# A change to a kernel

A Trainium2 kernel in Tile for eight cores. Each change is traced through the code before it is run; then its result is given, and at the end why.

## The inputs

From the reference program:

~~~python
D_MODEL = 1024
BATCH = 1
SEQ = 512
DEPTH = 2
CHUNK = 64
HEAD_DIM = 64
CONV_WIDTH = 4
ROPE_THETA = 10000.0
EPS = 1e-6
N_BRANCH = 4
LRU_WIDTH = D_MODEL
LRU_BLOCKS = D_MODEL // HEAD_DIM
LRU_BLOCK = LRU_WIDTH // LRU_BLOCKS
LRU_C = 8.0
SSD_WIDTH = D_MODEL
SSD_HEAD_DIM = 64
SSD_HEADS = SSD_WIDTH // SSD_HEAD_DIM
SSD_GROUPS = 2
SSD_STATE = 128
SSD_CONV_CH = SSD_WIDTH + 2 * SSD_GROUPS * SSD_STATE
SWA_HEADS = D_MODEL // HEAD_DIM
SWA_KV_HEADS = 4
SWA_WIDTH = SWA_HEADS * HEAD_DIM
SWA_KV_WIDTH = SWA_KV_HEADS * HEAD_DIM
WINDOW = 128
WINDOW_CHUNKS = WINDOW // CHUNK
DIFF_HEADS = D_MODEL // (2 * HEAD_DIM)
DIFF_WIDTH = DIFF_HEADS * 2 * HEAD_DIM
Q_BLOCK = 128
IN_SIZES = (LRU_WIDTH, LRU_WIDTH,
            SSD_WIDTH, SSD_CONV_CH, SSD_HEADS,
            SWA_WIDTH, SWA_KV_WIDTH, SWA_KV_WIDTH, SWA_WIDTH,
            DIFF_WIDTH, DIFF_WIDTH, DIFF_WIDTH, DIFF_WIDTH,
            N_BRANCH * D_MODEL)
D_IN = sum(IN_SIZES)
~~~

The reference program's inputs, by name, type and shape, before any split over the cores:

~~~text
x: bfloat16 [1, 512, 1024]
pre_norm_g: bfloat16 [2, 1024]
w_in: bfloat16 [2, 1024, 15376]
b_merge: bfloat16 [2, 4096]
lru_conv_w: bfloat16 [2, 4, 1024]
lru_conv_b: bfloat16 [2, 1024]
lru_w_r: bfloat16 [2, 16, 64, 64]
lru_b_r: bfloat16 [2, 1024]
lru_w_i: bfloat16 [2, 16, 64, 64]
lru_b_i: bfloat16 [2, 1024]
lru_lambda: bfloat16 [2, 1024]
ssd_conv_w: bfloat16 [2, 4, 1536]
ssd_conv_b: bfloat16 [2, 1536]
ssd_dt_bias: bfloat16 [2, 16]
ssd_a_log: bfloat16 [2, 16]
ssd_d: bfloat16 [2, 16]
ssd_norm_g: bfloat16 [2, 1024]
swa_sinks: bfloat16 [2, 16]
diff_lq1: bfloat16 [2, 64]
diff_lk1: bfloat16 [2, 64]
diff_lq2: bfloat16 [2, 64]
diff_lk2: bfloat16 [2, 64]
diff_norm_g: bfloat16 [2, 128]
w_branch: bfloat16 [2, 4, 1024, 1024]
w_out: bfloat16 [2, 1024, 1024]
post_norm_g: bfloat16 [2, 1024]
~~~

## The kernel

This version passes the check below. Parts that the changes do not touch are left out, as marked.

~~~python
import math
from contextlib import ExitStack
import ml_dtypes
import numpy as np
import concourse.bass as bass
from concourse import mybir
BF = mybir.dt.bfloat16
F32 = mybir.dt.float32
ACT = mybir.ActivationFunctionType
ALU = mybir.AluOpType
AX = mybir.AxisListType
RG = [list(range(8))]
ALL = ("core_a", "core_b", "hbm")
O_XA, O_GA, O_Z, O_XS, O_B, O_C, O_DT = 0, 1024, 2048, 3072, 4096, 4352, 4608
O_QC, O_KC, O_VC, O_GC = 4624, 5648, 5904, 6160
O_QD, O_KD, O_VD, O_GD, O_MG = 7184, 8208, 9232, 10256, 11280
EPS = 1e-6
NEG = -1e30
def input_shard_spec():
    return {
        "x": (None, ALL, None),
        "lru_conv_w": (None, None, ALL),
# ... lines 23 to 35 left out
def _consts():
    bf = ml_dtypes.bfloat16
    k = np.arange(128)
    ident = np.eye(128)
# ... lines 40 to 52 left out
    vlow = (k[:, None] > k[None, :]) * 1.0
    ones = np.ones((128, 128))
# ... lines 55 to 59 left out
    cos = np.tile(np.cos(ang), (4, 1))
    sin = np.tile(np.sin(ang), (4, 1))
# ... lines 62 to 69 left out
def kernel(tc, ins, outs):
    nc = tc.nc
    V, S, G, T = nc.vector, nc.scalar, nc.gpsimd, nc.tensor
# ... lines 73 to 80 left out
    with ctx:
        cp = ctx.enter_context(tc.sbuf_pool(name="const", bufs=1))
        wp = ctx.enter_context(tc.sbuf_pool(name="wts", bufs=1))
        ap = ctx.enter_context(tc.sbuf_pool(name="acts", bufs=1))
        tp = ctx.enter_context(tc.sbuf_pool(name="tmp", bufs=3))
# ... lines 86 to 88 left out
        def after(inst, dep):
            tc.add_manual_dep(inst.ins, dep.ins.name,
                              mybir.DependencyInfo(mybir.DependencyClass.Sync, mybir.DependencyReason.DATA),
                              reason="dma pacing")
        def behind(inst, dep):
            tc.add_manual_dep(inst.ins, dep.ins.name,
                              mybir.DependencyInfo(mybir.DependencyClass.NoSync, mybir.DependencyReason.DATA),
                              reason="issue order")
        LN_EXP, SILU, EXP = "natural_log_exp_and_others", "silu_and_others", "exp_and_others"
        def mmt():
            return pp.tile([128, 512], F32, name="mm", tag="mm")
        def mxt(dt=F32, n=512):
            return pq.tile([128, n], dt, name="mx", tag="mx")
        def dma(out, in_):
            return nc.sync.dma_start(out=out, in_=in_)
        def adma(out, in_):
            return nc.scalar.dma_start(out=out, in_=in_)
        S.preload_act_table_set(LN_EXP)
        xs_tok = cp.tile([64, 1024], BF, name="xs_tok")
        dma(xs_tok[:], ins["x"][0, :, :])
        cst = cp.tile([128, const_np.shape[1]], BF, name="cst")
        dma(cst[:, 0:256], const_dram[:, 0:256])
        def C(name):
            o, n = ccols[name]
            return cst[:, o:o + n]
        ident, ones = C("ident"), C("ones")
        prow0 = cp.tile([32, 128], BF, name="prow0")
# ... lines 116 to 118 left out
        W = [{}, {}]
        w_in = ins["w_in"]
        def wsrc(l, off, n):
            return w_in[l, :, bass.ds(off, n)].rearrange("(k p) c -> p k c", p=128)
# ... lines 123 to 128 left out
        def wload(l, key):
            out = []
            if key == "tok":
                t = wp.tile([128, 8, 130], BF, name="w_tok", tag="w_tok")
                out.append(dma(t[:, :, 0:128], wsrc(l, pid * 128 + O_VD, 128)))
                out.append(dma(t[:, :, 128:130], wsrc(l, pid * 2 + O_DT, 2)))
            elif key == "bk":
                t = wp.tile([128, 8, 128], BF, name="w_bk", tag="w_bk")
                for i, off in enumerate((O_B, O_KC)):
                    src = w_in[l, :, off:off + 512].rearrange("(k p) (g c) -> p k g c", p=128, g=2)
                    for g in range(2):
                        o = (2 * i + g) * 32
                        out.append(dma(t[:, :, o:o + 32], src[:, :, g, bass.ds(pid * 32, 32)]))
            elif key == "out":
                t = wp.tile([128, 8, 1024], BF, name="w_out", tag="w_out")
                src = ins["w_out"][l, :, :].rearrange("(k p) c -> p k c", p=128)
                for k in range(0, 8, 2):
                    out.append(dma(t[:, k:k + 2, :], src[:, k:k + 2, :]))
            elif key.startswith("br"):
                t = wp.tile([128, 8, 128], BF, name="w_" + key, tag="w_" + key)
                out.append(dma(t[:], ins["w_branch"][l, int(key[2]), :, :].rearrange("(k p) c -> p k c", p=128)))
            else:
                t = wp.tile([128, 8, 128], BF, name="w_" + key, tag="w_" + key)
                out.append(dma(t[:], wsrc(l, offs[key], 128)))
            W[l][key] = t
            return out
        prows = [cp.tile([32, 128], BF, name="prow%d" % i) for i in range(3)]
# ... lines 156 to 158 left out
        def prm(issue, batch, key, n, src):
            r = nrows[batch]
            rows[key] = batch, r
            out = prows[batch][r:r + n, :]
            if len(src.shape) == 3:
                out = out[:, 0:64].rearrange("r (g c) -> r g c", g=2)
            issue(out, src)
            nrows[batch] = r + n
        scw = ins["ssd_conv_w"][:, :, :].rearrange("l j c -> (l j) c")
        scb = ins["ssd_conv_b"]
        wload(0, "bk")
        prm(dma, 0, "scw_k", 8, scw[:, 1024:1536].rearrange("r (g c) -> r g c", g=2)[:, :, bass.ds(pid * 32, 32)])
        prm(dma, 0, "scb_k", 2, scb[:, 1024:1536].rearrange("r (g c) -> r g c", g=2)[:, :, bass.ds(pid * 32, 32)])
        wload(0, "tok")
        eps_c = cp.tile([128, 1], F32, name="eps_c")
        V.memset(eps_c[:], EPS)
        tiny_c = cp.tile([128, 1], F32, name="tiny_c")
        V.memset(tiny_c[:], 1e-18)
        lnh_c = cp.tile([128, 1], F32, name="lnh_c")
        V.memset(lnh_c[:], math.log(0.5))
        one_c = cp.tile([128, 1], F32, name="one_c")
        V.memset(one_c[:], 1.0)
        xt_ps = mxt(BF, 1024)
        for t in range(8):
            T.transpose(xt_ps[:, t * 64:(t + 1) * 64], xs_tok[:, t * 128:(t + 1) * 128], ident[0:64, 0:64])
        xT = cp.tile([128, 8, 64], F32, name="xT")
        V.tensor_copy(xT[:].rearrange("p a b -> p (a b)"), xt_ps[:, 0:512])
        pre_ps = mxt(BF, 1024)
        T.transpose(pre_ps[:, 0:32], prow0[:], ident[0:32, 0:32])
        pg = cp.tile([128, 32], F32, name="pg")
        V.tensor_copy(pg[:], pre_ps[:, 0:32])
        def rstd_of(out, ssq, n):
            S.activation(out, ssq, ACT.Ln, bias=eps_c[:, 0:1], scale=1.0 / n)
            S.activation(out, out, ACT.Exp, scale=-0.5)
        def prenorm(l, x_ps=None):
            sq = tp.tile([128, 8, 64], BF, name="sqn", tag="sqn", bufs=1)
            if x_ps is None:
                V.tensor_tensor(sq[:], xT[:], xT[:], ALU.mult)
            else:
                S.activation(sq[:].rearrange("p a b -> p (a b)"), x_ps, ACT.Square)
            hx = tp.tile([128, 8, 64], F32, name="hx", tag="hx", bufs=1)
            G.tensor_tensor(hx[:], xT[:], pg[:, 8 * l:8 * l + 8].unsqueeze(2).to_broadcast([128, 8, 64]), ALU.mult)
            ss = mxt()
            for t in range(8):
                T.matmul(ss[:, 0:64], ones, sq[:, t, :], start=(t == 0), stop=(t == 7))
            rs = tp.tile([128, 64], F32, name="rsn", tag="rsn", bufs=1)
            rstd_of(rs[:], ss[:, 0:64], 1024)
            hs = tp.tile([128, 8, 64], BF, name="hs", tag="hs", bufs=1)
            gate = V.tensor_tensor(hs[:], hx[:], rs[:].unsqueeze(1).to_broadcast([128, 8, 64]), ALU.mult)
            hT = ap.tile([128, 8, 8, 64], BF, name="hT", tag="hT")
            with tc.collective(replica_groups=RG, shared_outs=[hT[:]], sems=1) as cc:
                (r,) = cc.sems
                n = cc.remote_dma_broadcast_einops(hT[:], hs[:], remote_sem=r, repeat="R p t f -> S p t R f")
                cc.wait_inc(r, n, acquire=[hT[:]])
            return hT, gate
        hT, gate = prenorm(0, xt_ps[:, 0:512])
        sc = cp.tile([128, 4, 2, 2], BF, name="sc")
        for i, key in enumerate(("ssd_dt_bias", "ssd_a_log", "ssd_d", "swa_sinks")):
            d = dma(sc[:, i], ins[key][:, :].unsqueeze(0).to_broadcast([128, 2, 2]))
            if i == 0:
                after(d, gate)
        dtb, alog = sc[:, 0], sc[:, 1]
        wload(0, "qd")
        dma(cst[:, 256:], const_dram[:, 256:])
        wload(0, "kd")
        prm(dma, 1, "lcw", 8, ins["lru_conv_w"][:, :, :].rearrange("l j c -> (l j) c"))
        for k in ("lru_conv_b", "lru_b_r", "lru_b_i", "lru_lambda", "ssd_norm_g"):
            prm(dma, 1, k, 2, ins[k][:, :])
        prm(dma, 1, "dng", 2, ins["diff_norm_g"][:, :])
        prm(dma, 1, "scw_x", 8, scw[:, bass.ds(pid * 128, 128)])
        prm(dma, 1, "scb_x", 2, scb[:, bass.ds(pid * 128, 128)])
        prm(dma, 2, "bm", 8, ins["b_merge"][:, :].rearrange("l (n d) -> (l n) d", n=4)[:, bass.ds(pid * 128, 128)])
        wload(0, "xa")
        lq = cp.tile([128, 4, 2, 64], BF, name="lq")
        for i, key in enumerate(("diff_lq1", "diff_lk1", "diff_lq2", "diff_lk2")):
            dma(lq[:, i, :, :], ins[key][:, :].unsqueeze(0).to_broadcast([128, 2, 64]))
        wload(0, "xs")
        wri = cp.tile([128, 2, 2, 128], BF, name="wri")
        V.memset(wri[:], 0.0)
        for gi, key in enumerate(("lru_w_r", "lru_w_i")):
# ... lines 239 to 242 left out
        gselt = cp.tile([128, 8], BF, name="gselt")
        dma(gselt[:], gsel_dram[bass.ds(pid, 1), :].to_broadcast([128, 8]))
        for key in ("m0", "m3", "m2"):
            wload(0, key)
        pcs = [cp.tile([128, 32], F32, name="pc%d" % i) for i in range(3)]
        def P(key, i=0, n=1):
            batch, r = rows[key]
            return pcs[batch][:, r + i:r + i + n]
        def columns(batch, dep=None):
            ps = mxt(BF, 1024)
            i = T.transpose(ps[:, 0:32], prows[batch][:], ident[0:32, 0:32])
            if dep is not None:
                behind(i, dep)
            V.tensor_copy(pcs[batch][:], ps[:, 0:32])
# ... lines 257 to 259 left out
        dg = cp.tile([128, 2, 3, 4, 128], BF, name="dg")
        def diagonals(l, which):
            for ci in which:
                key = ("scw_k", "scw_x", "lcw")[ci]
                for j in range(4):
                    V.tensor_scalar(dg[:, l, ci, j, :], ident, P(key, 4 * l + j), None, ALU.mult)
        diagonals(0, range(1))
        xpads = []
        for ci in range(3):
            t = cp.tile([128, 516], BF, name="xpad%d" % ci)
            V.memset(t[:, 0:3], 0.0)
            xpads.append(t)
        sp4 = cp.tile([128, 2], F32, name="sp4")
        nsp4 = cp.tile([128, 2], F32, name="nsp4")
        tl = cp.tile([128, 2], F32, name="tl")
        hb = cp.tile([128, 12], F32, name="hb")
        pg2 = cp.tile([128, 16], F32, name="pg2")
        V.tensor_scalar(pg2[:], pg[:, 16:32], 0.5, None, ALU.mult)
        lam_init = [0.8 - 0.6 * math.exp(-0.3 * l) for l in range(2)]
        dngc = cp.tile([128, 2], F32, name="dngc")
        nea = cp.tile([128, 2, 2], F32, name="nea")
        sinkf = cp.tile([128, 2], F32, name="sinkf")
        nsink = cp.tile([128, 2], F32, name="nsink")
        dcf = cp.tile([128, 2], F32, name="dcf")
        nlam = cp.tile([128, 2], F32, name="nlam")
# ... lines 285 to 297 left out
        def setup_a():
            S.activation(nea[:], alog, ACT.Exp)
            V.tensor_scalar(nea[:], nea[:], -1.0, None, ALU.mult)
        def setup_attention(dep):
# ... lines 302 to 306 left out
            lqp = tp.tile([128, 8, 64], F32, name="lqp", tag="hx", bufs=1)
            lsum = cp.tile([128, 2, 2], F32, name="lsum")
            for i in range(2):
                behind(V.tensor_tensor(lqp[:, 2 * i:2 * i + 2, :], lq[:, 2 * i], lq[:, 2 * i + 1], ALU.mult), dep)
            V.tensor_reduce(lsum[:].rearrange("p a b -> p (a b)"), lqp[:, 0:4, :], AX.X, ALU.add)
            S.activation(lsum[:], lsum[:], ACT.Exp)
            V.tensor_tensor(nlam[:], lsum[:, 1, :], lsum[:, 0, :], ALU.subtract)
            for l in range(2):
                V.tensor_scalar(nlam[:, l:l + 1], nlam[:, l:l + 1], -lam_init[l], None, ALU.add)
        late_loads = ["gd", "m1", "m2", "gc"]
        for l in range(2):
            next_loads = []
            def flush_loads(dep=None):
                for key in next_loads:
                    for d in wload(1, key):
                        if dep is not None:
                            after(d, dep)
                next_loads.clear()
            def proj(key, m=128):
                ps = mmt()
                w = W[l][key]
                for k in range(8):
                    T.matmul(ps[0:m, :], w[:, k, :], hT[:, k, :, :].rearrange("p r t -> p (r t)"),
                                 start=(k == 0), stop=(k == 7))
                if l == 0 and key not in late_loads:
                    next_loads.append(key)
                return ps
            def conv_in(key, ci):
                ps = proj(key)
                S.activation(xpads[ci][:, 3:515], ps[:], ACT.Copy)
            def conv(ci):
                ps = mxt()
                for j in range(4):
                    T.matmul(ps[:], dg[:, l, ci, j, :], xpads[ci][:, j:j + 512], start=(j == 0), stop=(j == 3))
                return ps
            def silu_gate(key, name):
                ps = proj(key)
                o = ap.tile([128, 512], BF, name=name, tag=name)
                S.activation(o[:], ps[:], ACT.Silu)
                return o
            gates = [None] * 4
            def merge_gate(n):
                ps = proj("m%d" % n)
                g = ap.tile([128, 512], BF, name="gate%d" % n, tag="gate%d" % n)
                S.activation(g[:], ps[:], ACT.Tanh, bias=hb[:, 4 + 4 * l + n:5 + 4 * l + n], scale=0.5)
                gates[n] = g
            Ys = [ap.tile([128, 8, 512], BF, name="Y%d" % n, tag="Y%d" % n) for n in range(4)]
            YK = ap.tile([128, 8, 512], BF, name="YK", tag="YK")
            ssa = ap.tile([128, 8, 4], F32, name="ssa", tag="ssa")
            M = ap.tile([128, 8, 64], BF, name="M", tag="M")
            block = tc.collective(replica_groups=RG, shared_outs=[Y[:] for Y in Ys] + [ssa[:], M[:], YK[:]], sems=7)
            cc = block.__enter__()
            def gather(slot, dst, src, **pattern):
                n = cc.remote_dma_broadcast_einops(dst[:], src, remote_sem=cc.sems[slot], **pattern)
                cc.wait_inc(cc.sems[slot], n, acquire=[dst[:]])
            def share(y, n):
                gather(n, Ys[n], y[:], repeat="R p f -> S p R f")
                return Ys[n]
            def rotate(name, rot_ps, base):
                o = ap.tile([128, 512], BF, name=name, tag=name)
                V.tensor_tensor(o[:], base, C("cos"), ALU.mult)
                t2 = tp.tile([128, 512], BF, name="t2", tag="t2", bufs=2)
                V.tensor_tensor(t2[:], rot_ps[:], C("sin"), ALU.mult)
                V.tensor_tensor(o[:], o[:], t2[:], ALU.add)
                return o
            def rope(key, name, scale=1.0):
                ps = proj(key)
                qb = tp.tile([128, 512], BF, name="qb", tag="qb", bufs=2)
                S.activation(qb[:], ps[:], ACT.Copy, scale=scale)
                rps = mxt()
                T.matmul(rps[:], C("rot"), qb[:], start=True, stop=True)
                return rotate(name, rps, qb[:])
            conv_in("bk", 0)
            qd = rope("qd", "qdr", scale=0.125)
            vd = ap.tile([128, 4, 128], BF, name="vd", tag="vd")
            dtr = ap.tile([128, 4, 2], F32, name="dtr", tag="dtr")
            for i in range(4):
                ps = mmt()
                for k in range(8):
                    tok_mm = T.matmul(ps[:, 0:130], hT[:, k, 2 * i:2 * i + 2, :].rearrange("p r t -> p (r t)"),
                             W[l]["tok"][:, k, :], start=(k == 0), stop=(k == 7))
                V.tensor_tensor(dtr[:, i, :], ps[:, 128:130], dtb[:, l, :], ALU.add)
                tok_cp = V.tensor_copy(vd[:, i, :], ps[:, 0:128])
            if l == 0:
                next_loads.append("tok")
                setup_a()
                columns(1, tok_mm)
                columns(2, tok_mm)
                setup_lru()
                setup_attention(tok_cp)
            k_ps = conv(0)
            bk = ap.tile([128, 512], BF, name="bk", tag="yc")
            S.activation(bk[:], k_ps[:], ACT.Identity, bias=P("scb_k", l))
            gather(6, YK, bk[:], repeat="R p f -> S p R f")
            ax = tp.tile([128, 4, 2], F32, name="ax", tag="ax", bufs=1)
# ... lines 402 to 409 left out
            dt = ap.tile([128, 4, 2], F32, name="dt", tag="dt")
            V.scalar_tensor_tensor(dt[:], dtr[:], 0.0, ax[:], ALU.max, ALU.add)
            da = tp.tile([128, 2, 4], F32, name="da", tag="da", bufs=1)
            V.tensor_tensor(da[:].rearrange("p h c -> p c h"), dt[:],
                            nea[:, l, :].unsqueeze(1).to_broadcast([128, 4, 2]), ALU.mult)
            dah = tp.tile([128, 2, 4], BF, name="dah", tag="dah", bufs=1)
            V.tensor_copy(dah[:], da[:])
            dal = tp.tile([128, 2, 4], BF, name="dal", tag="dal", bufs=1)
            V.tensor_tensor(dal[:], da[:], dah[:], ALU.subtract)
            rh = ap.tile([128, 2, 8, 128], BF, name="rh", tag="rh")
# ... lines 420 to 424 left out
            def diff_scores(i):
                w = (i + 1) * 128
                pd = []
                nm = tp.tile([128, 4], F32, name="nm", tag="nm", bufs=4)
                views = [mxt()[:, 0:w] for t in range(2)]
                for t in range(2):
                    ts_ = slice(t * 64, (t + 1) * 64)
                    T.matmul(views[t], qd[ts_, i * 128:(i + 1) * 128], kd[ts_, 0:w], start=True, stop=False)
                    T.matmul(views[t][:, w - 64:w], C("mask_l")[0:1, :], C("mask_r")[0:1, :], start=False, stop=True)
                    V.tensor_reduce(nm[:, t:t + 1], views[t], AX.X, ALU.max, negate=True)
                for t in range(2):
                    p = tp.tile([128, 512], BF, name="pd", tag="pd", bufs=4)
                    S.activation(p[:, 0:w], views[t], ACT.Exp, bias=nm[:, t:t + 1], accum_out=nm[:, 2 + t:3 + t])
                    pd.append(p)
                V.reciprocal(nm[:, 2:4], nm[:, 2:4])
                dd = [tp.tile([128, 128], BF, name="dd", tag="dd", bufs=4) for t in range(2)]
                V.tensor_scalar(dd[0][:], ident, nm[:, 2:3], None, ALU.mult)
                V.tensor_scalar(dd[1][:], ident, nm[:, 3:4], nlam[:, l:l + 1], ALU.mult, ALU.mult)
                diff_pd[i] = pd, dd
            def diff_out(i):
                w = (i + 1) * 128
                pd, dd = diff_pd.pop(i)
                aps = mxt()
                for j in range(i + 1):
                    js = slice(j * 128, (j + 1) * 128)
                    for t in range(2):
                        T.matmul(aps[:, js], pd[t][:, js], dd[t][:], start=(t == 0), stop=(t == 1))
                at = tp.tile([128, 512], BF, name="at", tag="at", bufs=2)
                V.tensor_copy(at[:, 0:w], aps[:, 0:w])
                for j in range(i + 1):
                    T.matmul(od_ps[:, i * 128:(i + 1) * 128], vd[:, j, :], at[:, j * 128:(j + 1) * 128],
                             start=(j == 0), stop=(j == i))
# ... lines 457 to 459 left out
            u = ap.tile([128, 512], BF, name="u", tag="u")
# ... lines 461 to 464 left out
            bc, ccv, kv = [ap.tile([128, 512], BF, name=n, tag=n) for n in ("bc", "ccv", "kv")]
            kraw, vraw = kv[0:64, :], kv[64:128, :]
            for i, t, n, base in ((2, kraw, 2, (pid // 2) * 2), (3, vraw, 2, (pid // 2) * 2),
                                  (0, bc[:], 4, grp * 4), (1, ccv[:], 4, grp * 4)):
                for j in range(n):
                    dma(t[j * 32:(j + 1) * 32],
                        YK[i * 32:(i + 1) * 32, bass.ds(base + j, 1), :].rearrange("p o f -> p (o f)"))
                if l == 0 and i != 2:
                    wload(0, {3: "m1", 0: "z", 1: "ga"}[i])
            if l == 0:
                for key in ("gc", "gd", "br0", "br2", "br1", "br3", "out"):
                    wload(0, key)
                flush_loads()
            else:
                for key in late_loads + ["br0", "br2", "br1", "br3", "out"]:
                    wload(1, key)
            diff_scores(2)
            diff_out(1)
            r_ps = mxt()
            T.matmul(r_ps[:], wri[:, l, 0, :], u[:], start=True, stop=True)
            tr = tp.tile([128, 512], F32, name="tr", tag="f32")
            S.activation(tr[:], r_ps[:], ACT.Tanh, bias=hb[:, l:l + 1], scale=0.5)
            i_ps = mxt()
            T.matmul(i_ps[:], wri[:, l, 1, :], u[:], start=True, stop=True)
            ti = tp.tile([128, 512], BF, name="ti", tag="ti", bufs=1)
            S.activation(ti[:], i_ps[:], ACT.Tanh, bias=hb[:, 2 + l:3 + l], scale=0.5)
            th = ap.tile([128, 512], F32, name="th", tag="th")
            S.activation(th[:], tr[:], ACT.Tanh, bias=sp4[:, l:l + 1], scale=sp4[:, l:l + 1])
            a = ap.tile([128, 512], F32, name="a", tag="a")
            S.activation(a[:], tr[:], ACT.Exp, bias=nsp4[:, l:l + 1], scale=nsp4[:, l:l + 1])
            a2 = tp.tile([128, 512], F32, name="a2", tag="f32")
            G.tensor_tensor(a2[:], a[:], a[:], ALU.mult)
            V.scalar_tensor_tensor(th[:], a2[:], 1.0, th[:], ALU.add, ALU.mult)
            iu = tp.tile([128, 512], F32, name="iu", tag="f32")
            V.scalar_tensor_tensor(iu[:], ti[:], 1.0, u[:], ALU.add, ALU.mult)
            dec = ap.tile([128, 2, 4, 128], BF, name="dec", tag="dec")
            ecs = ap.tile([128, 2, 4, 128], BF, name="ecs", tag="ecs")
            for dst, lhs in ((dec, C("vlow")), (ecs, ones)):
                for h in range(2):
                    ps = mxt()
                    for i in range(2):
                        T.matmul(ps[:], lhs, rh[:, i, 4 * h:4 * h + 4, :].rearrange("p c l -> p (c l)"),
                                 start=(i == 0), stop=(i == 1))
                    S.activation(dst[:, h].rearrange("p c l -> p (c l)"), ps[:], ACT.Exp)
            merge_gate(0)
            kr_ps, kd_ps = mxt(), mxt()
            T.matmul(kr_ps[:], C("rdup")[0:64, :], kraw, start=True, stop=True)
            T.matmul(kd_ps[:], C("idup")[0:64, :], kraw, start=True, stop=True)
            kc = rotate("kcr", kr_ps, kd_ps[:])
            merge_gate(3)
            S.preload_act_table_set(LN_EXP)
            diff_scores(3)
            diff_out(2)
            mx = tp.tile([128, 8], F32, name="mxr", tag="mxr", bufs=1)
            sps = []
            for half in range(2):
                ps = mxt()
                sps.append(ps)
                for c in range(4 * half, 4 * half + 4):
                    o = (c % 4) * 128
                    for h in range(2):
# ... lines 526 to 529 left out
                        else:
                            T.matmul(ps[hs_, o:o + 64], q, kc[hs_, c * 64:(c + 1) * 64], start=True, stop=True)
                            if c:
                                T.matmul(ps[hs_, o + 64:o + 128], q, kc[hs_, (c - 1) * 64:c * 64], start=True, stop=True)
                    if c == 0:
                        T.matmul(ps[:, 64:128], ones[0:1, :], C("mask_r")[0:1, :], start=True, stop=True)
                V.tensor_reduce(mx[:, 4 * half:4 * half + 4], ps[:].rearrange("p (c k) -> p c k", c=4), AX.X, ALU.max,
                                negate=True)
            V.tensor_scalar(mx[:], mx[:], nsink[:, l:l + 1], None, ALU.min)
            S.activation(th[:], th[:], ACT.Ln, bias=tiny_c[:, 0:1])
            S.activation(th[:], th[:], ACT.Exp, bias=lnh_c[:, 0:1], scale=0.5)
            V.tensor_tensor(iu[:], iu[:], th[:], ALU.mult)
            hh = tp.tile([128, 512], F32, name="hh", tag="f32")
            V.tensor_tensor_scan(hh[:], a[:], iu[:], 0.0, ALU.mult, ALU.add)
            diff_out(3)
            pw = ap.tile([128, 8, 128], BF, name="pw", tag="pw")
            sw = tp.tile([128, 8], F32, name="sw", tag="sw", bufs=1)
            for c in range(8):
                S.activation(pw[:, c, :], sps[c // 4][:, (c % 4) * 128:(c % 4 + 1) * 128], ACT.Exp,
                             bias=mx[:, c:c + 1], accum_out=sw[:, c:c + 1])
            es = tp.tile([128, 8], F32, name="es", tag="es", bufs=1)
# ... lines 551 to 554 left out
            v1 = ap.tile([128, 4, 64], BF, name="v1", tag="v1")
            v2 = ap.tile([128, 4, 64], BF, name="v2", tag="v2")
# ... lines 557 to 560 left out
            sqd = tp.tile([128, 512], BF, name="sqd", tag="sqg", bufs=2)
            S.activation(sqd[:], od_ps[:], ACT.Square)
            S.preload_act_table_set(SILU)
            S.activation(bc[:], bc[:], ACT.Silu)
            S.activation(ccv[:], ccv[:], ACT.Silu)
            xs_ps = conv(1)
            xsc = ap.tile([128, 512], BF, name="xsc", tag="xsc")
            S.activation(xsc[:], xs_ps[:], ACT.Silu, bias=P("scb_x", l))
            sz = silu_gate("z", "sz")
            sga = silu_gate("ga", "sga")
            ya = ap.tile([128, 512], BF, name="ya", tag="ya")
# ... lines 572 to 577 left out
            xdt = ap.tile([128, 8, 64], BF, name="xdt", tag="xdt")
            V.tensor_tensor(xdt[:], tps[:, 512:1024].rearrange("p (a b) -> p a b", b=64),
                            dt[:].rearrange("p c h -> p (c h)").unsqueeze(2).to_broadcast([128, 8, 64]), ALU.mult)
            xde = ap.tile([128, 8, 64], BF, name="xde", tag="xde")
            for h in range(2):
                V.tensor_tensor(xde[:].rearrange("p (c h) d -> p c h d", h=2)[:, :, h, :],
                                xdt[:].rearrange("p (c h) d -> p c h d", h=2)[:, :, h, :],
                                dec[:, h, :, 127:128].to_broadcast([128, 4, 64]), ALU.mult)
            bt = ap.tile([128, 4, 128], BF, name="bt", tag="bt")
            S.activation(bt[:].rearrange("p a b -> p (a b)"), tps[:, 0:512], ACT.Copy)
            cb_ps = mxt()
            for c in range(4):
                T.matmul(cb_ps[:, c * 128:(c + 1) * 128], bc[:, c * 128:(c + 1) * 128], ccv[:, c * 128:(c + 1) * 128],
                         start=True, stop=True)
            cdc = ap.tile([128, 2, 3, 128], BF, name="cdc", tag="cdc")
            for h in range(2):
                V.tensor_tensor(cdc[:, h], ccv[:, 128:512].rearrange("p (c l) -> p c l", c=3), ecs[:, h, 1:4, :], ALU.mult)
            cbm = ap.tile([128, 4, 128], BF, name="cbm", tag="cbm")
            V.tensor_tensor(cbm[:], cb_ps[:].rearrange("p (c l) -> p c l", c=4),
                            C("upper").unsqueeze(1).to_broadcast([128, 4, 128]), ALU.mult)
            mt = ap.tile([128, 2, 4, 128], BF, name="mt", tag="mt")
# ... lines 599 to 604 left out
            st = ap.tile([128, 3, 128], BF, name="st", tag="st")
# ... lines 606 to 618 left out
            yg = ap.tile([128, 512], F32, name="yg", tag="yg")
# ... lines 620 to 624 left out
            dgw = tp.tile([128, 8, 128], BF, name="dgw", tag="dgw", bufs=1)
            pT = ap.tile([128, 8, 128], BF, name="pT", tag="pT")
            for half in range(2):
# ... lines 628 to 632 left out
                S.activation(o, ps[:], ACT.Copy)
            ow_ps = mxt()
            for c in range(8):
                vv = (v1 if c % 2 else v2)[:, c // 2, :]
                for h in range(2):
                    T.matmul(ow_ps[h * 64:(h + 1) * 64, c * 64:(c + 1) * 64], vv, pT[:, c, h * 64:(h + 1) * 64],
                             start=True, stop=True)
            yc = ap.tile([128, 512], BF, name="yc", tag="yc")
            V.tensor_tensor(yc[:], ow_ps[:], sgc[:], ALU.mult)
            Y2 = share(yc, 2)
            sqg = tp.tile([128, 512], BF, name="sqg", tag="sqg", bufs=2)
            S.activation(sqg[:], yg[:], ACT.Square)
            ssp = mxt()
            for i in range(4):
                T.matmul(ssp[:, i:i + 1], sqg[:, i * 128:(i + 1) * 128], ones[:, 0:1], start=True, stop=True)
            sst = ap.tile([128, 4], F32, name="sst", tag="sst")
            V.tensor_copy(sst[:], ssp[:, 0:4])
            gather(4, ssa, sst[:], repeat="R p f -> S p R f")
            sgd = silu_gate("gd", "sgd")
            sd_ps = mxt()
            T.matmul(sd_ps[:], ones, sqd[:], start=True, stop=True)
            S.preload_act_table_set(LN_EXP)
            ssm = tp.tile([128, 8, 4], F32, name="ssm", tag="ssm", bufs=1)
            V.tensor_tensor(ssm[:], ssa[:], gselt[:].unsqueeze(2).to_broadcast([128, 8, 4]), ALU.mult)
            rsg = tp.tile([128, 4], F32, name="rsg", tag="rsg", bufs=1)
            V.tensor_reduce(rsg[:], ssm[:].rearrange("p r c -> p c r"), AX.X, ALU.add)
            rstd_of(rsg[:], rsg[:], 512)
            drs = tp.tile([128, 4, 128], BF, name="drs", tag="drs", bufs=1)
            for i in range(4):
                V.tensor_scalar(drs[:, i, :], ident, rsg[:, i:i + 1], None, ALU.mult)
            rb_ps = mxt()
            T.matmul(rb_ps[:], ones, drs[:].rearrange("p a b -> p (a b)"), start=True, stop=True)
            yb = ap.tile([128, 512], BF, name="yb", tag="yb")
            V.scalar_tensor_tensor(yb[:], yg[:], P("ssd_norm_g", l), rb_ps[:], ALU.mult, ALU.mult)
            Y1 = share(yb, 1)
            rsd = tp.tile([128, 512], F32, name="rsd", tag="rsd", bufs=1)
            rstd_of(rsd[:], sd_ps[:], 128)
            V.scalar_tensor_tensor(rsd[:], od_ps[:], dngc[:, l:l + 1], rsd[:], ALU.mult, ALU.mult)
            yd = ap.tile([128, 512], BF, name="yd", tag="yd")
            V.tensor_tensor(yd[:], rsd[:], sgd[:], ALU.mult)
            Y3 = share(yd, 3)
            S.preload_act_table_set(EXP)
            merge_gate(2)
            merge_gate(1)
            S.preload_act_table_set(LN_EXP)
            if l == 0:
                diagonals(1, range(3))
            acc = None
            for i, (n, Y) in enumerate(((0, Y0), (2, Y2), (1, Y1), (3, Y3))):
                ps = mmt()
                for k in range(8):
                    T.matmul(ps[:], W[l]["br%d" % n][:, k, :], Y[:, k, :], start=(k == 0), stop=(k == 7))
                t = tp.tile([128, 512], F32, name="mrg", tag="f32")
                V.scalar_tensor_tensor(t[:], gates[n][:], 1.0, ps[:], ALU.add, ALU.mult)
                if acc is None:
                    acc = t
                elif i < 3:
                    V.tensor_tensor(acc[:], acc[:], t[:], ALU.add)
                else:
                    mg = ap.tile([128, 512], BF, name="mg", tag="mg")
                    V.tensor_tensor(mg[:], acc[:], t[:], ALU.add)
            gather(5, M, mg[:].rearrange("p (s f) -> p s f", s=8), rearrange="R p S f -> S p R f")
            block.__exit__(None, None, None)
            o_ps = mmt()
            for d in range(8):
                for k in range(8):
                    i = T.matmul(o_ps[:, d * 64:(d + 1) * 64], W[l]["out"][:, k, d * 128:(d + 1) * 128], M[:, k, :],
                                 start=(k == 0), stop=(k == 7))
                    if l == 0 and d == 0 and k == 0:
                        flush_loads(i)
            sqo = tp.tile([128, 512], BF, name="sqo", tag="sqn", bufs=1)
            S.activation(sqo[:], o_ps[:], ACT.Square, scale=0.5)
            ss = mxt()
            for t in range(8):
                T.matmul(ss[:, 0:64], ones, sqo[:, t * 64:(t + 1) * 64], start=(t == 0), stop=(t == 7))
            rso = tp.tile([128, 64], F32, name="rso", tag="rsn", bufs=1)
            rstd_of(rso[:], ss[:, 0:64], 1024)
            ot = tp.tile([128, 8, 64], F32, name="ot", tag="hx", bufs=1)
            V.tensor_tensor(ot[:], o_ps[:].rearrange("p (a b) -> p a b", a=8),
                            pg2[:, 8 * l:8 * l + 8].unsqueeze(2).to_broadcast([128, 8, 64]), ALU.mult)
            V.tensor_tensor(ot[:], ot[:], rso[:].unsqueeze(1).to_broadcast([128, 8, 64]), ALU.mult)
            if l == 0:
                V.tensor_tensor(xT[:], xT[:], ot[:], ALU.add)
                hT, _ = prenorm(1)
            else:
                xo = ap.tile([128, 8, 64], BF, name="xo", tag="xo")
                fo = ap.tile([64, 1024], BF, name="fo", tag="fo")
                full = wp.tile([64, 2, 8, 512], BF, name="full", tag="w_out")
# ... lines 721 to 727 left out
                for hf in range(2):
                    with tc.collective(replica_groups=RG, shared_outs=[full[:, hf]], sems=1) as cc:
                        (r,) = cc.sems
                        n = cc.remote_dma_broadcast_einops(full[:, hf], fo[:, hf * 512:(hf + 1) * 512], remote_sem=r,
                                                           repeat="R p f -> S p R f")
                        cc.wait_inc(r, n, acquire=[full[:, hf]])
                    nc.sync.dma_start(out=dst[:, :, hf * 512:(hf + 1) * 512], in_=full[:, hf])
~~~

## The check

Each version is built for the chip and then run in the instruction-level simulator with its race detector on. The run must end, and the outputs must be finite and agree with the reference within bounds. A version can fail by a data race, a semaphore race, a deadlock, NaN or inf, wrong values, a read of memory that it has not written, or a refusal by the build. The simulator fills memory that was never written with NaN and refuses most reads of bytes that still belong to an earlier tile. Tile gives a tile its slot at its first write; tiles of one tag take their slots in the order in which the code first writes them, while other ready work may be reordered; a deadlock over slots is found when the kernel is built.

## Change 1, to the kernel above

~~~diff
--- before.py
+++ after.py
@@ -169,13 +169,9 @@
         wload(0, "bk")
         prm(dma, 0, "scw_k", 8, scw[:, 1024:1536].rearrange("r (g c) -> r g c", g=2)[:, :, bass.ds(pid * 32, 32)])
         prm(dma, 0, "scb_k", 2, scb[:, 1024:1536].rearrange("r (g c) -> r g c", g=2)[:, :, bass.ds(pid * 32, 32)])
-        wload(0, "tok")
-        eps_c = cp.tile([128, 1], F32, name="eps_c")
-        V.memset(eps_c[:], EPS)
-        tiny_c = cp.tile([128, 1], F32, name="tiny_c")
-        V.memset(tiny_c[:], 1e-18)
-        lnh_c = cp.tile([128, 1], F32, name="lnh_c")
-        V.memset(lnh_c[:], math.log(0.5))
+        pows = cp.tile([128, 2], F32, name="pows")
+        V.memset(pows[:, 0:1], -0.5)
+        V.memset(pows[:, 1:2], 0.5)
         one_c = cp.tile([128, 1], F32, name="one_c")
         V.memset(one_c[:], 1.0)
         xt_ps = mxt(BF, 1024)
@@ -187,38 +183,45 @@
         T.transpose(pre_ps[:, 0:32], prow0[:], ident[0:32, 0:32])
         pg = cp.tile([128, 32], F32, name="pg")
         V.tensor_copy(pg[:], pre_ps[:, 0:32])
-        def rstd_of(out, ssq, n):
-            S.activation(out, ssq, ACT.Ln, bias=eps_c[:, 0:1], scale=1.0 / n)
-            S.activation(out, out, ACT.Exp, scale=-0.5)
+        def rstd_of(out, ms):
+            V.tensor_scalar(out, ms, EPS, None, ALU.add)
+            G.tensor_tensor(out, out, pows[:, 0:1].to_broadcast([128, out.shape[1]]), ALU.pow)
+        def keep_busy(n, w, dep):
+            ps = mxt()
+            for i in range(n):
+                behind(T.matmul(ps[:, 0:w], ident, cst[:, 0:w], start=True, stop=True), dep)
         def prenorm(l, x_ps=None):
             sq = tp.tile([128, 8, 64], BF, name="sqn", tag="sqn", bufs=1)
             if x_ps is None:
-                V.tensor_tensor(sq[:], xT[:], xT[:], ALU.mult)
+                V.scalar_tensor_tensor(sq[:], xT[:], 1.0 / 1024, xT[:], ALU.mult, ALU.mult)
             else:
-                S.activation(sq[:].rearrange("p a b -> p (a b)"), x_ps, ACT.Square)
+                S.activation(sq[:].rearrange("p a b -> p (a b)"), x_ps, ACT.Square, scale=1.0 / 32)
             hx = tp.tile([128, 8, 64], F32, name="hx", tag="hx", bufs=1)
-            G.tensor_tensor(hx[:], xT[:], pg[:, 8 * l:8 * l + 8].unsqueeze(2).to_broadcast([128, 8, 64]), ALU.mult)
+            V.tensor_tensor(hx[:], xT[:], pg[:, 8 * l:8 * l + 8].unsqueeze(2).to_broadcast([128, 8, 64]), ALU.mult)
             ss = mxt()
             for t in range(8):
-                T.matmul(ss[:, 0:64], ones, sq[:, t, :], start=(t == 0), stop=(t == 7))
+                i = T.matmul(ss[:, 0:64], ones, sq[:, t, :], start=(t == 0), stop=(t == 7))
+            keep_busy(*((16, 256) if l == 0 else (12, 512)), i)
             rs = tp.tile([128, 64], F32, name="rsn", tag="rsn", bufs=1)
-            rstd_of(rs[:], ss[:, 0:64], 1024)
+            rstd_of(rs[:], ss[:, 0:64])
             hs = tp.tile([128, 8, 64], BF, name="hs", tag="hs", bufs=1)
-            gate = V.tensor_tensor(hs[:], hx[:], rs[:].unsqueeze(1).to_broadcast([128, 8, 64]), ALU.mult)
-            hT = ap.tile([128, 8, 8, 64], BF, name="hT", tag="hT")
-            with tc.collective(replica_groups=RG, shared_outs=[hT[:]], sems=1) as cc:
-                (r,) = cc.sems
-                n = cc.remote_dma_broadcast_einops(hT[:], hs[:], remote_sem=r, repeat="R p t f -> S p t R f")
-                cc.wait_inc(r, n, acquire=[hT[:]])
+            hT = [ap.tile([128, 8, 4, 64], BF, name="hT%d" % i, tag="hT%d" % i) for i in range(2)]
+            with tc.collective(replica_groups=RG, shared_outs=[t[:] for t in hT], sems=2) as cc:
+                for i in range(2):
+                    kk = slice(4 * i, 4 * i + 4)
+                    gate = V.tensor_tensor(hs[:, kk], hx[:, kk], rs[:].unsqueeze(1).to_broadcast([128, 4, 64]), ALU.mult)
+                    cc.remote_dma_broadcast_einops(hT[i][:], hs[:, kk], remote_sem=cc.sems[i],
+                                                   repeat="R p t f -> S p R t f")
+                for i in range(2):
+                    cc.wait_inc(cc.sems[i], 16, acquire=[hT[i][:]])
             return hT, gate
         hT, gate = prenorm(0, xt_ps[:, 0:512])
         sc = cp.tile([128, 4, 2, 2], BF, name="sc")
+        after(wload(0, "qd")[0], gate)
+        wload(0, "tok")
         for i, key in enumerate(("ssd_dt_bias", "ssd_a_log", "ssd_d", "swa_sinks")):
-            d = dma(sc[:, i], ins[key][:, :].unsqueeze(0).to_broadcast([128, 2, 2]))
-            if i == 0:
-                after(d, gate)
+            dma(sc[:, i], ins[key][:, :].unsqueeze(0).to_broadcast([128, 2, 2]))
         dtb, alog = sc[:, 0], sc[:, 1]
-        wload(0, "qd")
         dma(cst[:, 256:], const_dram[:, 256:])
         wload(0, "kd")
         prm(dma, 1, "lcw", 8, ins["lru_conv_w"][:, :, :].rearrange("l j c -> (l j) c"))
@@ -313,23 +316,19 @@
             V.tensor_tensor(nlam[:], lsum[:, 1, :], lsum[:, 0, :], ALU.subtract)
             for l in range(2):
                 V.tensor_scalar(nlam[:, l:l + 1], nlam[:, l:l + 1], -lam_init[l], None, ALU.add)
-        late_loads = ["gd", "m1", "m2", "gc"]
         for l in range(2):
-            next_loads = []
-            def flush_loads(dep=None):
-                for key in next_loads:
+            def flush_loads(dep, keys):
+                for key in keys:
                     for d in wload(1, key):
-                        if dep is not None:
-                            after(d, dep)
-                next_loads.clear()
+                        after(d, dep)
             def proj(key, m=128):
                 ps = mmt()
                 w = W[l][key]
                 for k in range(8):
-                    T.matmul(ps[0:m, :], w[:, k, :], hT[:, k, :, :].rearrange("p r t -> p (r t)"),
+                    i = T.matmul(ps[0:m, :], w[:, k, :], hT[k // 4][:, :, k % 4, :],
                                  start=(k == 0), stop=(k == 7))
-                if l == 0 and key not in late_loads:
-                    next_loads.append(key)
+                    if k == 7:
+                        last_mm[0] = i
                 return ps
             def conv_in(key, ci):
                 ps = proj(key)
@@ -345,6 +344,7 @@
                 S.activation(o[:], ps[:], ACT.Silu)
                 return o
             gates = [None] * 4
+            last_mm = [None]
             def merge_gate(n):
                 ps = proj("m%d" % n)
                 g = ap.tile([128, 512], BF, name="gate%d" % n, tag="gate%d" % n)
@@ -377,18 +377,19 @@
                 T.matmul(rps[:], C("rot"), qb[:], start=True, stop=True)
                 return rotate(name, rps, qb[:])
             conv_in("bk", 0)
+            if l == 1:
+                flush_loads(last_mm[0], ("m0", "m3", "z", "ga"))
             qd = rope("qd", "qdr", scale=0.125)
             vd = ap.tile([128, 4, 128], BF, name="vd", tag="vd")
             dtr = ap.tile([128, 4, 2], F32, name="dtr", tag="dtr")
             for i in range(4):
                 ps = mmt()
                 for k in range(8):
-                    tok_mm = T.matmul(ps[:, 0:130], hT[:, k, 2 * i:2 * i + 2, :].rearrange("p r t -> p (r t)"),
+                    tok_mm = T.matmul(ps[:, 0:130], hT[k // 4][:, 2 * i:2 * i + 2, k % 4, :],
                              W[l]["tok"][:, k, :], start=(k == 0), stop=(k == 7))
                 V.tensor_tensor(dtr[:, i, :], ps[:, 128:130], dtb[:, l, :], ALU.add)
                 tok_cp = V.tensor_copy(vd[:, i, :], ps[:, 0:128])
             if l == 0:
-                next_loads.append("tok")
                 setup_a()
                 columns(1, tok_mm)
                 columns(2, tok_mm)
@@ -472,11 +473,10 @@
                 if l == 0 and i != 2:
                     wload(0, {3: "m1", 0: "z", 1: "ga"}[i])
             if l == 0:
-                for key in ("gc", "gd", "br0", "br2", "br1", "br3", "out"):
+                for key in ("gd", "gc", "br0", "br3", "br2", "br1", "out"):
                     wload(0, key)
-                flush_loads()
             else:
-                for key in late_loads + ["br0", "br2", "br1", "br3", "out"]:
+                for key in ("gd", "gc", "br0", "br3", "br2", "m2", "m1", "br1", "out"):
                     wload(1, key)
             diff_scores(2)
             diff_out(1)
@@ -495,24 +495,25 @@
             a2 = tp.tile([128, 512], F32, name="a2", tag="f32")
             G.tensor_tensor(a2[:], a[:], a[:], ALU.mult)
             V.scalar_tensor_tensor(th[:], a2[:], 1.0, th[:], ALU.add, ALU.mult)
+            G.tensor_tensor(th[:], th[:], pows[:, 1:2].to_broadcast([128, 512]), ALU.pow)
             iu = tp.tile([128, 512], F32, name="iu", tag="f32")
             V.scalar_tensor_tensor(iu[:], ti[:], 1.0, u[:], ALU.add, ALU.mult)
             dec = ap.tile([128, 2, 4, 128], BF, name="dec", tag="dec")
             ecs = ap.tile([128, 2, 4, 128], BF, name="ecs", tag="ecs")
-            for dst, lhs in ((dec, C("vlow")), (ecs, ones)):
+            for dst, lhs, c0 in ((dec, C("vlow"), 0), (ecs, ones, 1)):
+                w = (4 - c0) * 128
                 for h in range(2):
                     ps = mxt()
                     for i in range(2):
-                        T.matmul(ps[:], lhs, rh[:, i, 4 * h:4 * h + 4, :].rearrange("p c l -> p (c l)"),
+                        T.matmul(ps[:, 0:w], lhs, rh[:, i, 4 * h + c0:4 * h + 4, :].rearrange("p c l -> p (c l)"),
                                  start=(i == 0), stop=(i == 1))
-                    S.activation(dst[:, h].rearrange("p c l -> p (c l)"), ps[:], ACT.Exp)
+                    S.activation(dst[:, h, c0:4].rearrange("p c l -> p (c l)"), ps[:, 0:w], ACT.Exp)
             merge_gate(0)
             kr_ps, kd_ps = mxt(), mxt()
             T.matmul(kr_ps[:], C("rdup")[0:64, :], kraw, start=True, stop=True)
             T.matmul(kd_ps[:], C("idup")[0:64, :], kraw, start=True, stop=True)
             kc = rotate("kcr", kr_ps, kd_ps[:])
             merge_gate(3)
-            S.preload_act_table_set(LN_EXP)
             diff_scores(3)
             diff_out(2)
             mx = tp.tile([128, 8], F32, name="mxr", tag="mxr", bufs=1)
@@ -536,9 +537,7 @@
                 V.tensor_reduce(mx[:, 4 * half:4 * half + 4], ps[:].rearrange("p (c k) -> p c k", c=4), AX.X, ALU.max,
                                 negate=True)
             V.tensor_scalar(mx[:], mx[:], nsink[:, l:l + 1], None, ALU.min)
-            S.activation(th[:], th[:], ACT.Ln, bias=tiny_c[:, 0:1])
-            S.activation(th[:], th[:], ACT.Exp, bias=lnh_c[:, 0:1], scale=0.5)
-            V.tensor_tensor(iu[:], iu[:], th[:], ALU.mult)
+            V.scalar_tensor_tensor(iu[:], iu[:], 0.5, th[:], ALU.mult, ALU.mult)
             hh = tp.tile([128, 512], F32, name="hh", tag="f32")
             V.tensor_tensor_scan(hh[:], a[:], iu[:], 0.0, ALU.mult, ALU.add)
             diff_out(3)
@@ -559,7 +558,12 @@
             V.tensor_copy(v2[0:64, :, :], v1[0:64, :, :])
             V.tensor_copy(v2[64:128, 1:4, :], v1[64:128, 0:3, :])
             sqd = tp.tile([128, 512], BF, name="sqd", tag="sqg", bufs=2)
-            S.activation(sqd[:], od_ps[:], ACT.Square)
+            S.activation(sqd[:], od_ps[:], ACT.Square, scale=128 ** -0.5)
+            sd_ps = mxt()
+            T.matmul(sd_ps[:], ones, sqd[:], start=True, stop=True)
+            rsd = tp.tile([128, 512], F32, name="rsd", tag="rsd", bufs=1)
+            rstd_of(rsd[:], sd_ps[:])
+            V.scalar_tensor_tensor(rsd[:], od_ps[:], dngc[:, l:l + 1], rsd[:], ALU.mult, ALU.mult)
             S.preload_act_table_set(SILU)
             S.activation(bc[:], bc[:], ACT.Silu)
             S.activation(ccv[:], ccv[:], ACT.Silu)
@@ -585,6 +589,10 @@
                                 dec[:, h, :, 127:128].to_broadcast([128, 4, 64]), ALU.mult)
             bt = ap.tile([128, 4, 128], BF, name="bt", tag="bt")
             S.activation(bt[:].rearrange("p a b -> p (a b)"), tps[:, 0:512], ACT.Copy)
+            sgd = silu_gate("gd", "sgd")
+            yd = ap.tile([128, 512], BF, name="yd", tag="yd")
+            V.tensor_tensor(yd[:], rsd[:], sgd[:], ALU.mult)
+            Y3 = share(yd, 3)
             cb_ps = mxt()
             for c in range(4):
                 T.matmul(cb_ps[:, c * 128:(c + 1) * 128], bc[:, c * 128:(c + 1) * 128], ccv[:, c * 128:(c + 1) * 128],
@@ -637,51 +645,42 @@
                 for h in range(2):
                     T.matmul(ow_ps[h * 64:(h + 1) * 64, c * 64:(c + 1) * 64], vv, pT[:, c, h * 64:(h + 1) * 64],
                              start=True, stop=True)
-            yc = ap.tile([128, 512], BF, name="yc", tag="yc")
-            V.tensor_tensor(yc[:], ow_ps[:], sgc[:], ALU.mult)
-            Y2 = share(yc, 2)
             sqg = tp.tile([128, 512], BF, name="sqg", tag="sqg", bufs=2)
-            S.activation(sqg[:], yg[:], ACT.Square)
+            S.activation(sqg[:], yg[:], ACT.Square, scale=512 ** -0.5)
             ssp = mxt()
             for i in range(4):
                 T.matmul(ssp[:, i:i + 1], sqg[:, i * 128:(i + 1) * 128], ones[:, 0:1], start=True, stop=True)
             sst = ap.tile([128, 4], F32, name="sst", tag="sst")
             V.tensor_copy(sst[:], ssp[:, 0:4])
             gather(4, ssa, sst[:], repeat="R p f -> S p R f")
-            sgd = silu_gate("gd", "sgd")
-            sd_ps = mxt()
-            T.matmul(sd_ps[:], ones, sqd[:], start=True, stop=True)
-            S.preload_act_table_set(LN_EXP)
+            yc = ap.tile([128, 512], BF, name="yc", tag="yc")
+            V.tensor_tensor(yc[:], ow_ps[:], sgc[:], ALU.mult)
+            Y2 = share(yc, 2)
             ssm = tp.tile([128, 8, 4], F32, name="ssm", tag="ssm", bufs=1)
             V.tensor_tensor(ssm[:], ssa[:], gselt[:].unsqueeze(2).to_broadcast([128, 8, 4]), ALU.mult)
             rsg = tp.tile([128, 4], F32, name="rsg", tag="rsg", bufs=1)
             V.tensor_reduce(rsg[:], ssm[:].rearrange("p r c -> p c r"), AX.X, ALU.add)
-            rstd_of(rsg[:], rsg[:], 512)
+            rstd_of(rsg[:], rsg[:])
             drs = tp.tile([128, 4, 128], BF, name="drs", tag="drs", bufs=1)
             for i in range(4):
                 V.tensor_scalar(drs[:, i, :], ident, rsg[:, i:i + 1], None, ALU.mult)
             rb_ps = mxt()
             T.matmul(rb_ps[:], ones, drs[:].rearrange("p a b -> p (a b)"), start=True, stop=True)
             yb = ap.tile([128, 512], BF, name="yb", tag="yb")
-            V.scalar_tensor_tensor(yb[:], yg[:], P("ssd_norm_g", l), rb_ps[:], ALU.mult, ALU.mult)
+            yb_op = V.scalar_tensor_tensor(yb[:], yg[:], P("ssd_norm_g", l), rb_ps[:], ALU.mult, ALU.mult)
             Y1 = share(yb, 1)
-            rsd = tp.tile([128, 512], F32, name="rsd", tag="rsd", bufs=1)
-            rstd_of(rsd[:], sd_ps[:], 128)
-            V.scalar_tensor_tensor(rsd[:], od_ps[:], dngc[:, l:l + 1], rsd[:], ALU.mult, ALU.mult)
-            yd = ap.tile([128, 512], BF, name="yd", tag="yd")
-            V.tensor_tensor(yd[:], rsd[:], sgd[:], ALU.mult)
-            Y3 = share(yd, 3)
-            S.preload_act_table_set(EXP)
             merge_gate(2)
             merge_gate(1)
             S.preload_act_table_set(LN_EXP)
             if l == 0:
+                flush_loads(yb_op, ("bk", "qd"))
+            if l == 0:
                 diagonals(1, range(3))
             acc = None
-            for i, (n, Y) in enumerate(((0, Y0), (2, Y2), (1, Y1), (3, Y3))):
+            for i, (n, Y) in enumerate(((0, Y0), (3, Y3), (2, Y2), (1, Y1))):
                 ps = mmt()
                 for k in range(8):
-                    T.matmul(ps[:], W[l]["br%d" % n][:, k, :], Y[:, k, :], start=(k == 0), stop=(k == 7))
+                    br_mm = T.matmul(ps[:], W[l]["br%d" % n][:, k, :], Y[:, k, :], start=(k == 0), stop=(k == 7))
                 t = tp.tile([128, 512], F32, name="mrg", tag="f32")
                 V.scalar_tensor_tensor(t[:], gates[n][:], 1.0, ps[:], ALU.add, ALU.mult)
                 if acc is None:
@@ -691,6 +690,7 @@
                 else:
                     mg = ap.tile([128, 512], BF, name="mg", tag="mg")
                     V.tensor_tensor(mg[:], acc[:], t[:], ALU.add)
+            keep_busy(8, 512, br_mm)
             gather(5, M, mg[:].rearrange("p (s f) -> p s f", s=8), rearrange="R p S f -> S p R f")
             block.__exit__(None, None, None)
             o_ps = mmt()
@@ -699,14 +699,14 @@
                     i = T.matmul(o_ps[:, d * 64:(d + 1) * 64], W[l]["out"][:, k, d * 128:(d + 1) * 128], M[:, k, :],
                                  start=(k == 0), stop=(k == 7))
                     if l == 0 and d == 0 and k == 0:
-                        flush_loads(i)
+                        flush_loads(i, ("tok", "kd", "xa", "xs", "qc"))
             sqo = tp.tile([128, 512], BF, name="sqo", tag="sqn", bufs=1)
-            S.activation(sqo[:], o_ps[:], ACT.Square, scale=0.5)
+            S.activation(sqo[:], o_ps[:], ACT.Square, scale=0.5 / 32)
             ss = mxt()
             for t in range(8):
                 T.matmul(ss[:, 0:64], ones, sqo[:, t * 64:(t + 1) * 64], start=(t == 0), stop=(t == 7))
             rso = tp.tile([128, 64], F32, name="rso", tag="rsn", bufs=1)
-            rstd_of(rso[:], ss[:, 0:64], 1024)
+            rstd_of(rso[:], ss[:, 0:64])
             ot = tp.tile([128, 8, 64], F32, name="ot", tag="hx", bufs=1)
             V.tensor_tensor(ot[:], o_ps[:].rearrange("p (a b) -> p a b", a=8),
                             pg2[:, 8 * l:8 * l + 8].unsqueeze(2).to_broadcast([128, 8, 64]), ALU.mult)
~~~

### Trace

1. The hunks in order.
   - Constants: `eps_c`, `tiny_c`, `lnh_c` go; `pows` [128,2] comes; the layer-0 "tok" load moves.
   - `rstd_of`: vector add, then GpSimd `pow`. `keep_busy`: PE matmuls into an `mx` PSUM tile.
   - `prenorm`: scaled squares; `hx` moves to the vector engine; `hT` becomes two [128,8,4,64] tiles with two semaphores and a wait of 16.
   - Start loads: "qd" is paced by `gate`, then "tok", then `sc`.
   - `flush_loads` takes keys; `proj` and the tok matmuls index `hT[k // 4]`; `last_mm` is new.
   - Layer-0 and layer-1 load orders change.
   - `th` gets a GpSimd `pow`; `ecs` is filled for chunks 1 to 3 only; the Ln/Exp pair goes.
   - `sd_ps`, `rsd`, `sgd`, `yd`, `Y3` move earlier; `yc`/`Y2` move after gather 4.
   - `yb_op`, the branch order, `keep_busy(8, 512, br_mm)` and the final square's scale change.

2. Removed names. Every printed use of `eps_c`, `tiny_c` and `lnh_c` is removed in the same diff. `setup_lru` and lines 402 to 409 are left out, so a use there cannot be excluded; nothing printed shows one. `pows` is written by two memsets before the first `rstd_of`.

3. Does `rstd_of` give the same number? Before: exp(-0.5·ln(ssq/n + EPS)). Now the squares arrive already divided. Layer-0 prenorm uses scale 1/32, squared 1/1024. Layer-1 prenorm multiplies by `1.0 / 1024`. The output norm uses (0.5/32)² = 0.25/1024, matching 0.5² with n=1024. `sqd` uses 1/128 and `sqg` 1/512. All agree, and EPS is added once, after the sum; for `rsg`, that is after the reduction over ranks. `V.tensor_scalar` reads PSUM and writes an SBUF tile; GpSimd then touches only `out` and `pows`, both SBUF. The Trainium skill bars GpSimd from PSUM (its PSUM page), and the split respects that. The broadcast widths are `out.shape[1]` = 64, 512 and 4, which fit [128,64], [128,512] and [128,4]. Whether GpSimd `tensor_tensor` takes `pow`, the Trainium skill does not say; this stays a residual risk.

4. `keep_busy` for l=0: w=256, reading `ident` and `cst[:, 0:256]`. Only columns 0:256 are loaded then; `dma(cst[:, 256:], ...)` is traced later. Would it reach unwritten bytes? No: the tuple `(16, 256) if l == 0` keeps it inside. Layer 1 and the merge use 512, after the second load was traced, so Tile orders them by that write. Output [128,512] fp32 is one bank. Each matmul starts and stops alone, so re-writing the same columns accumulates nothing, and the PE writes in program order. The tile has no reader and is released after its last matmul. `behind` adds an edge from an earlier instruction on the same engine: no cycle.

5. Slots of `mx` in the first prenorm: `xt_ps`, `pre_ps`, `ss`, then the busy tile. `xt_ps` is freed by the copy and the Square, `pre_ps` by the copy into `pg`. Neither waits for the busy tile, and the busy tile waits only for earlier ones. The pool depth is left out, but no order here loops.

6. `hT` layout. Source `hs[:, kk]` is [128,4,64] = p t f; destination is [128,8,4,64] = p R t f; the pattern "R p t f -> S p R t f" fits. For k=0, `hT[0][:, :, 0, :]` is the features of old k=0 over all ranks; k=3 gives `hT[0]` index 3; k=4 gives `hT[1]` index 0; k=7 gives `hT[1]` index 3. `hs[:, kk]` covers t 0–3 and 4–7, so the mapping holds. Token order is rank-major, as before.

7. Operand shape. The rhs is now [128,8,64] with a rank step of 256 elements instead of a flattened [128,512]. Its partitions still come from dim 0; the remaining 8×64 = 512 columns equal the output's. The stationary slice `[:, 2 * i:2 * i + 2, k % 4, :]` has 2×64 = 128 columns for 128 output partitions. The SBUF page allows later dims as element steps, so the hardware form is legal. Whether the builder insists on equal ranks is not shown.

8. The wait of 16. Before: `n = cc.remote_dma_broadcast_einops(...)` and `wait_inc(r, n)`. Now a literal 16, once per semaphore. Is 16 the whole of one broadcast's arrivals? The printed code never shows the value of n. Eight senders each post to every receiver; if a sender's 16 engines are divided over 8 destinations, two increments each give 8×2 = 16. With 16 per sender the total would be 128 and the wait would pass early. The Trainium skill says a DMA's semaphore counts 16, but does not give this remote count. Each semaphore does carry exactly one broadcast, so the two halves cannot fill each other's count. The division is consistent with 16 but remains an inference.

9. Source reuse in that block: trip i=1 writes `hs[:, 4:8]` while broadcast 0 reads `hs[:, 0:4]`; these are disjoint. Layer-1 `hT0`/`hT1` reuse one-slot tags whose layer-0 readers are all traced earlier, and the shared outputs are declared to the collective.

10. Loads for layer 1. Needed: bk, qd, tok, kd, xa, xs, qc, m0–m3, z, ga, gd, gc, four branches, out. Supplied: bk, qd after `yb_op`; tok, kd, xa, xs, qc after the first `out` matmul; m0, m3, z, ga after layer 1's first projection; gd, gc, br0, br3, br2, m2, m1, br1, out after the YK reads. All are covered once and before use: the first m0 projection follows that list. Each one-slot weight tile waits only on layer-0 readers already traced. Could the SP queue stall behind `yb_op`? `yb_op` needs rank statistics and layer-0 work, none of which is behind those loads. `last_mm` is bound before the first `conv_in`, and k == 7 fills it.

11. Start order: "qd" waits for `gate`, which needs `xT`, `pg` and `rs`; their DMAs stand ahead of it in the code. "tok" is loaded before its matmuls in the layer loop. No circle.

12. `th`: (1 + a²)·tanh(x) equals 1 − a² with x = sp4·(tr+1), non-negative when sp4 is positive (`setup_lru` left out). pow(0, 0.5) is 0, so dropping `tiny_c` adds no infinity. `iu·0.5·th` equals the old exp(0.5·ln th + ln 0.5) factor.

13. `ecs`: c0=1, w=384, source chunks 4h+1..4h+3, destination `dst[:, h, 1:4]`; chunk 0 is never written. The printed reader is `ecs[:, h, 1:4, :]`, which is covered. `dec` keeps c0=0, and its reader of all four chunks is satisfied. Lines 599 to 618 are partly left out; three states with a zero start need no chunk-0 decay.

14. The moved tail. `rsd` reads `od_ps` (one PSUM input) and SBUF; `yd` follows `sgd`, whose "gd" load is now first in its list. Slot 3's gather is still its own semaphore, as are 4, 2 and 1, so the new order crosses no counts. Branches run 0, 3, 2, 1 with gates 2 and 1 made before; a sum of four is unaffected. `acc` plus one `mrg` tile live fits three `f32` slots. Dropped table preloads: Tanh and Exp already alternate in the printed code without a preload between, and the Trainium skill's ScalarE page says a load is placed before any activation that needs one.

15. Weighing. No certain fault is found. First met among the risks would be a refusal over the three-dimensional matmul operands or `pow`, next a race if 16 is short of the remote count, then an unseen reader of `ecs` chunk 0. The riskiest new access is the read of `hT[i]` after the literal wait; it is closed by `cc.wait_inc(cc.sems[i], 16, acquire=[hT[i][:]])` if 8 senders give 2 each. The forecast is a pass.

Verdict before the run: it passes the check (chance of passing: 77 in 100).

### Result

The version was refused by the build.

~~~text
AssertionError: matmul: the stationary operand (lhsT) lowers to [[2048, 128], [256, 2], [1, 64]], which must be a [K, M] pattern with exactly one free dimension (got 3 dims including the partition dim); slice or rearrange lhsT so its free dims merge (the compiler back end: "RHS AP can only have one free dimension")
~~~

## Trying a fix

The message refuses a stationary operand of pattern [[2048, 128], [256, 2], [1, 64]]. `hT[k // 4][:, 2 * i:2 * i + 2, k % 4, :]` gives it: a row of 8·4·64 = 2048 elements, two ranks 4·64 = 256 apart, 64 tokens each. 256 is not 64, so the two free dimensions cannot merge; step 7 took this for legal. The change's rank-major `hT`, with the `rearrange` dropped, set it off. In `proj`, `hT` is the moving operand, which the message does not concern. A repair must supply one free dimension per stationary operand. One 64-token matmul per rank, written to its own 64 output partitions, does so and keeps the split tiles with their new rank-major layout. No other printed stationary operand has this form.

~~~diff
--- before.py
+++ after.py
@@ -385,7 +385,8 @@
             for i in range(4):
                 ps = mmt()
-                for k in range(8):
-                    tok_mm = T.matmul(ps[:, 0:130], hT[k // 4][:, 2 * i:2 * i + 2, k % 4, :],
-                             W[l]["tok"][:, k, :], start=(k == 0), stop=(k == 7))
+                for r in range(2):
+                    for k in range(8):
+                        tok_mm = T.matmul(ps[r * 64:(r + 1) * 64, 0:130], hT[k // 4][:, 2 * i + r, k % 4, :],
+                                 W[l]["tok"][:, k, :], start=(k == 0), stop=(k == 7))
                 V.tensor_tensor(dtr[:, i, :], ps[:, 128:130], dtb[:, l, :], ALU.add)
                 tok_cp = V.tensor_copy(vd[:, i, :], ps[:, 0:128])
~~~

Each stationary slice is now [128, 64] with unit step, and `ow_ps` already uses 64-partition outputs at 0 and 64. Rank r fills partitions 64r to 64r+63, so the token order stays. Its eight accumulating matmuls run before the other rank's and cover other quadrants, so neither group's start clears the other's bits. `tok_mm` is still the last matmul. Each semaphore gains 8·2 = 16, as waited for. The GpSimd `pow` and left-out readers of `ecs` remain risks; a pass is likelier. Chance of passing: 80 in 100.

The patched version passed the check.

The pass confirms that one free dimension per stationary operand meets the build's rule, and that the three-dimensional moving slice in `proj` is accepted. The patch cures the fault for the check and keeps the new layout. It gives up the single 128-token matmul: each layer issues 64 tok matmuls in place of 32. Another place to mend is the layout of `hT`, with token runs of neighbouring ranks adjacent. The patched version was not run on a chip.

## Why change 1 failed

The deciding rule, that lhsT must have exactly one free dimension, comes from the message. Two free dims, each of more than one element, merge only if the outer step equals the inner extent times the inner step.

Before the change rank stood next to token: `hT[:, k, 2 * i:2 * i + 2, :].rearrange("p r t -> p (r t)")` has rank step 64 and merges to 128 columns. That adjacency protected the tok matmul.

On a chip. The build refuses this version, so no program exists and nothing reaches a chip.

The trace in hindsight. Step 7 went wrong. It counted "2×64 = 128 columns for 128 output partitions" and went on to "so the hardware form is legal", treating the stationary operand like the moving one. Element count was checked; whether the two free dims merge was not. The step had just written down a rank step of 256 elements, and the diff visibly drops `.rearrange("p r t -> p (r t)")` from the tok matmul. That showed an operand with a dim that cannot be flattened. The one-free-dim rule itself is in the message, not in the printed kernel. Step 15 did name a refusal over "three-dimensional matmul operands or `pow`" as the first risk that would be met, without separating the two operands; it then called the read after the literal wait the riskiest access, and that was not where the version failed.

Step 8's inference holds: `repeat=` pushes 2 per sender, so 8 senders give 16. The other things named as risks (GpSimd `pow`, the literal 16, unwritten `ecs` chunk 0) stand unchanged in the patched version.

To carry over. When a tile's dims are reordered, lower each matmul's stationary slice to its steps and check that the free dims merge into one, that is, that each outer step equals the next inner extent times its step. A vanished `rearrange` on lhsT is one place to look.
